# A change to a kernel

A Trainium2 kernel in Tile. Each change is traced through the code before it is run; then its result is given, and at the end why.

## The inputs

From the reference program:

~~~python
D_MODEL = 1024
BATCH = 1
SEQ = 256
DEPTH = 2
ATT_HEADS = 8
ATT_HEAD_DIM = 64
ATT_WIDTH = ATT_HEADS * ATT_HEAD_DIM
POOL_GROUPS = 4
POOL_GROUP_DIM = 64
POOL_WIDTH = POOL_GROUPS * POOL_GROUP_DIM
POOL_WINDOWS = (2, 4, 8, 16)
HGRN_HEADS = 4
HGRN_KEY_DIM = 64
HGRN_VAL_DIM = 64
HGRN_WIDTH = HGRN_HEADS * HGRN_KEY_DIM
MIX_WIDTH = ATT_WIDTH + POOL_WIDTH + HGRN_HEADS * HGRN_VAL_DIM
DILATED_GROUPS = ((128, 1), (512, 4), (2048, 16))
NUM_BUCKETS = 32
MAX_DISTANCE = 1024
HGRN_CHUNK = 64
D_FF = 2816
IN_SPLITS = (ATT_WIDTH, ATT_WIDTH, ATT_WIDTH, POOL_WIDTH,
             HGRN_WIDTH, HGRN_HEADS * HGRN_VAL_DIM, HGRN_WIDTH, HGRN_WIDTH,
             HGRN_HEADS * HGRN_VAL_DIM)
IN_COLS = sum(IN_SPLITS)
EPS = 1e-6
NEG = -1e30
kernel_name = "hybrid_dilated_pool_hgrn2_encoder"
_drawn_inputs = setup_inputs
def setup_inputs(seed: int = 0) -> dict:
    key = jax.random.key(seed)
    ks = jax.random.split(key, 20)
    nrm = lambda k, shape, sc: jax.random.normal(k, shape, jnp.float32) * sc
    return {
        "x": nrm(ks[0], (BATCH, SEQ, D_MODEL), 1.0),
        "ffn1_norm": 1.0 + nrm(ks[1], (DEPTH, D_MODEL), 0.1),
        "ffn1_w_gate": nrm(ks[2], (DEPTH, D_MODEL, D_FF), D_MODEL ** -0.5),
        "ffn1_w_up": nrm(ks[3], (DEPTH, D_MODEL, D_FF), D_MODEL ** -0.5),
        "ffn1_w_down": nrm(ks[4], (DEPTH, D_FF, D_MODEL), D_FF ** -0.5),
        "mix_norm": 1.0 + nrm(ks[5], (DEPTH, D_MODEL), 0.1),
        "w_in": nrm(ks[6], (DEPTH, D_MODEL, IN_COLS), D_MODEL ** -0.5),
        "q_norm": 1.0 + nrm(ks[7], (DEPTH, ATT_HEADS, ATT_HEAD_DIM), 0.1),
        "k_norm": 1.0 + nrm(ks[8], (DEPTH, ATT_HEADS, ATT_HEAD_DIM), 0.1),
        "rel_bias": nrm(ks[9], (NUM_BUCKETS, ATT_HEADS), 0.5),
        "pool_w": nrm(ks[10], (DEPTH, POOL_GROUPS, POOL_GROUP_DIM, POOL_GROUP_DIM), POOL_GROUP_DIM ** -0.5),
        "pool_scale": 1.0 + nrm(ks[11], (DEPTH, POOL_WIDTH), 0.1),
        "hgrn_lb_logits": nrm(ks[12], (2, DEPTH, HGRN_WIDTH), 1.0),
        "hgrn_norm": 1.0 + nrm(ks[13], (DEPTH, HGRN_VAL_DIM), 0.1),
        "w_out": nrm(ks[14], (DEPTH, MIX_WIDTH, D_MODEL), MIX_WIDTH ** -0.5),
        "ffn2_norm": 1.0 + nrm(ks[15], (DEPTH, D_MODEL), 0.1),
        "ffn2_w_gate": nrm(ks[16], (DEPTH, D_MODEL, D_FF), D_MODEL ** -0.5),
        "ffn2_w_up": nrm(ks[17], (DEPTH, D_MODEL, D_FF), D_MODEL ** -0.5),
        "ffn2_w_down": nrm(ks[18], (DEPTH, D_FF, D_MODEL), D_FF ** -0.5),
    }
def setup_inputs(seed=0):
    import zlib
    import numpy as np
    out = dict(_drawn_inputs(seed))
    spreads = {}
    factors = {'q_norm': 4.349, 'k_norm': 4.621}
    for name, (base, spread) in spreads.items():
        noise = np.random.default_rng([zlib.crc32(name.encode()), seed]).standard_normal(out[name].shape)
        drawn = base * np.exp(spread * noise) if base else spread * noise
        out[name] = __import__('jax').numpy.asarray(drawn.astype(out[name].dtype))
    for name, factor in factors.items():
        out[name] = (out[name] * factor).astype(out[name].dtype)
    return out
~~~

## The kernel

This version passes the check below.

~~~python
from contextlib import ExitStack, nullcontext
import numpy as np
import concourse.bass as bass
import concourse.tile as tile
from concourse import mybir
F32 = mybir.dt.float32
F32R = mybir.dt.float32r
U8 = mybir.dt.uint8
AF = mybir.ActivationFunctionType
ALU = mybir.AluOpType
PSUM = bass.MemoryType.PSUM
DRAM = bass.MemoryType.DRAM
P = 128
D = 1024
T = 256
KC = D // P
DFF = 2816
NB = DFF // 256
DEPTH = 2
EPS = 1e-6
NEG = -1e30
LEVELS = (1, 2, 4, 8, 16)
C_GAIN = 0
C_QG = 48
C_KG = 56
C_PS = 64
C_HN = 68
C_LB = 70
C_PW = 78
N_PRM = C_PW + 512
K_ID = 0
K_BO = 128
N_CST = 256
HALF = 1024
IN_NAMES = ("hq", "q", "k", "zh", "hg", "v")
OUT_NAMES = ("pool", "a0", "rec", "a1")
WIDE = ("q", "k", "zh", "v")
IN_STEPS = [(nm, c) for nm in IN_NAMES for c in range(4 if nm in WIDE else 2)]
ORDER = (
    (
        "c:0 ga c:1 gb c:2 uv c:3 c:4 mm:0 c:5 put:0 mm:1 up:2 ns:q c:6 put:1 c:7 mm:2 up:4 c:8 put:2 nq:0 nq:1 c:9 mm:4 up:8 ns:k put:4 "
        "c:10 c:11 mm:8 up:16 put:8 c:12 nk:0 nk:1 c:13 sc:0 mm:16 up:32 put:16 c:14 sc:1 mm:32 up:64 put:32 band "
        "c:15 sc:2 tr:0 tr:1 mm:64 up:128 put:64 c:16 sc:3 tr:2 tr:3 mm:128 put:128 join c:17 tr:4 tr:5 pool c:18 rec rn1 tr:6 "
        "c:19 rn2 tr:7 o:pool pv:0 pv:1 o:a0 pv:2 pv:3 o:rec o:a1 "
    ),
    (
        "c:0 ga c:1 gb c:2 uv c:3 c:4 c:5 mm:0 ns:q put:0 c:6 mm:1 up:2 put:1 c:7 c:8 nq:0 nq:1 mm:2 up:4 put:2 c:9 ns:k mm:4 up:8 put:4 "
        "c:10 c:11 mm:8 up:16 put:8 c:12 nk:0 nk:1 c:13 mm:16 up:32 put:16 c:14 sc:0 mm:32 up:64 put:32 band "
        "c:15 sc:1 mm:64 up:128 put:64 tr:0 c:16 sc:2 tr:1 tr:2 mm:128 put:128 join c:17 sc:3 tr:3 tr:4 pool c:18 rec rn1 tr:5 "
        "c:19 rn2 tr:6 tr:7 o:pool pv:0 pv:1 o:a0 pv:2 pv:3 o:rec o:a1 "
    ),
)
LOOK = 4
FIRST = 400
T2 = 16
FFN_HALVES = 6 * NB
IN_HALVES = 24
OUT_HALVES = 8
N_HALVES = DEPTH * (2 * FFN_HALVES + IN_HALVES + OUT_HALVES)
class Trunk:
    def __init__(self, ctx, tc, x_in, wall, prm_in, rel_in, cst_in, cst2_in, msk_in, band_in, y_out):
        self.tc, self.nc = tc, tc.nc
        self.wall, self.y_out = wall, y_out
        nc = self.nc
        pool = lambda name, bufs=1, **k: ctx.enter_context(tc.tile_pool(name=name, bufs=bufs, **k))
        self.cp = pool("const")
        self.stg = pool("stage", 4)
        self.whl = pool("whl", LOOK + 1)
        self.xp = pool("xp")
        self.wk = pool("wk", 2)
        self.mx = pool("mx")
        self.pg = pool("pg", 4, space=PSUM)
        self.py = pool("py", 4, space=PSUM)
        self.dr = pool("dr", space=DRAM)
        self.stage_t, self.split_t = {}, {}
        self.n_dma = 0
        self.n_split = 0
        self.cur = 0
        self.pending = self.then = None
        self.look = LOOK
        self.x = self.cp.tile([P, 2, D], F32, name="x")
        self.prm = self.cp.tile([P, N_PRM], F32, name="prm")
        self.cst = self.cp.tile([P, N_CST], F32, name="cst")
        self.msk = self.cp.tile([P, 2 * len(LEVELS), 64], U8, name="msk")
        self.ones = self.cp.tile([P, P], F32, name="ones")
        self.bias = self.cp.tile([P, 2, 8, T], F32, name="bias")
        self.lbc = self.cp.tile([P, 3, 4], F32, name="lbc")
        self.band = self.cp.tile([P, 4, 2, T], F32, name="band")
        self.qgs = self.cp.tile([P, 8], F32, name="qgs")
        xr = x_in.rearrange("p (t d) -> p t d", t=2)
        self.ident = self.cst[:, K_ID:K_ID + P]
        nc.scalar.dma_start(self.ident, cst_in[:, K_ID:K_ID + P])
        nc.scalar.dma_start(self.prm[:, 0:C_PW], prm_in[:, 0:C_PW])
        w0 = self.stage_t[0] = self.stg.tile([P, HALF], F32, tag="stage", name="stage")
        self.n_dma = 1
        for dh in range(2):
            s = slice(dh * 512, dh * 512 + 512)
            for tt in range(2):
                nc.sync.dma_start(self.x[:, tt, s], xr[:, tt, s])
            if dh == 0:
                for j in range(2):
                    q = slice(j * HALF // 2, (j + 1) * HALF // 2)
                    nc.sync.dma_start(w0[:, q], wall[0][:, q])
        self.feed_dma(2)
        self.prm_in, self.cst_in = prm_in, cst_in
        self.bones = self.cp.tile([P, P], F32R, name="bones")
        cols = self.cp.tile([P, 4], F32, name="cols")
        self.eps, self.one = (cols[:, n:n + 1] for n in range(2))
        nc.vector.memset(self.eps, EPS)
        nc.vector.memset(self.one, 1.0)
        nc.vector.memset(self.ones, 1.0)
        self.rel_in, self.cst2_in, self.msk_in, self.band_in = rel_in, cst2_in, msk_in, band_in
    def feed_dma(self, upto):
        nc = self.nc
        while self.n_dma <= min(upto, N_HALVES - 1):
            t = self.stg.tile([P, HALF], F32, tag="stage", name="stage")
            nc.sync.dma_start(t, self.wall[self.n_dma])
            self.stage_t[self.n_dma] = t
            self.n_dma += 1
    def feed_split(self, upto):
        while self.n_split <= min(upto, N_HALVES - 1):
            self.split_part(self.n_split, 0, HALF)
            self.n_split += 1
    def split_part(self, i, c0, c1):
        nc = self.nc
        self.feed_dma(i)
        if c0 == 0:
            self.split_t[i] = (self.whl.tile([P, HALF], F32R, tag="hi", name="whi"),
                               self.whl.tile([P, HALF], F32R, tag="lo", name="wlo"))
        (hi, lo), st, s = self.split_t[i], self.stage_t[i], slice(c0, c1)
        nc.scalar.activation(hi[:, s], st[:, s], AF.Copy)
        nc.vector.tensor_tensor(lo[:, s], st[:, s], hi[:, s].bitcast(F32), op=ALU.subtract)
    def ahead(self, i):
        self.feed_dma(i + LOOK + 4)
        self.feed_split(i + self.look)
    def mm3(self, out, wh, wl, ah, al, start, stop):
        nc = self.nc
        nc.tensor.matmul(out, lhsT=wh, rhs=ah, start=start, stop=False, skip_group_check=True)
        nc.tensor.matmul(out, lhsT=wh, rhs=al, start=False, stop=False, skip_group_check=True)
        nc.tensor.matmul(out, lhsT=wl, rhs=ah, start=False, stop=stop, skip_group_check=True)
    def mm3t(self, out, ah, al, wh, wl, start, stop):
        nc = self.nc
        nc.tensor.matmul(out, lhsT=ah, rhs=wh, start=start, stop=False, skip_group_check=True)
        nc.tensor.matmul(out, lhsT=ah, rhs=wl, start=False, stop=False, skip_group_check=True)
        nc.tensor.matmul(out, lhsT=al, rhs=wh, start=False, stop=stop, skip_group_check=True)
    def half(self, i, n):
        hi, lo = self.split_t[i]
        v = lambda t: t.rearrange("p (k c) -> p k c", k=n)
        return v(hi), v(lo)
    def late_turn(self):
        if self.pending is not None:
            self.pending()
            self.pending = None
            self.look = min(self.look + 1, LOOK)
    def gate_up(self, i0, gu, mid=None):
        for q in range(4):
            if q == 1:
                self.late_turn()
            if q == 2 and mid is not None:
                mid()
            if q == 3 and self.then is not None:
                self.then()
                self.then, self.look = None, LOOK
            self.ahead(i0 + q)
            wh, wl = self.half(i0 + q, 2)
            for tt in range(2):
                s = slice(tt * P, tt * P + P)
                for kk in range(2):
                    k = 2 * q + kk
                    self.mm3t(gu[tt], self.xh[:, k, s], self.xl[:, k, s], wh[:, kk, :], wl[:, kk, :],
                              start=(k == 0), stop=(k == KC - 1))
    def proj_pair(self, i0, accs, mid=None):
        self.ahead(i0)
        ws = [self.half(i0 + n, KC) for n in range(4)]
        order = [(kc, n) for kc in range(4) for n in range(4)] + [(kc, n) for n in range(4) for kc in range(4, KC)]
        for kc, n in order:
            if (kc, n) == (2, 0):
                self.late_turn()
            if (kc, n) == (KC - 1, 1) and mid is not None:
                mid()
            wh, wl = ws[n]
            self.mm3(accs[n // 2][:, n % 2, :], wh[:, kc, :], wl[:, kc, :], self.xh[:, kc, :], self.xl[:, kc, :],
                     start=(kc == 0 and n % 2 == 0), stop=(kc == KC - 1 and n % 2 == 1))
    def proj_half(self, i, acc, c):
        self.ahead(i)
        wh, wl = self.half(i, KC)
        for kc in range(KC):
            self.mm3(acc[:, c, :], wh[:, kc, :], wl[:, kc, :], self.xh[:, kc, :], self.xl[:, kc, :],
                     start=(kc == 0 and c == 0), stop=(kc == KC - 1 and c == 1))
    def wide_half(self, i, accs, c):
        self.ahead(i)
        wh, wl = self.half(i, 2)
        for tt in range(2):
            s = slice(tt * P, tt * P + P)
            for kk in range(2):
                k = 2 * c + kk
                self.mm3t(accs[tt], self.xh[:, k, s], self.xl[:, k, s], wh[:, kk, :], wl[:, kk, :],
                          start=(k == 0), stop=(k == KC - 1))
    def down(self, i, ys, ah, al, first, last, mid=None, post=None):
        for dh in range(2):
            self.ahead(i + dh)
            wh, wl = self.half(i + dh, 2)
            for tt in range(2):
                s = slice(tt * P, tt * P + P)
                for f in range(2):
                    self.mm3t(ys[2 * dh + tt], ah[:, f, s], al[:, f, s], wh[:, f, :], wl[:, f, :],
                              start=(first and f == 0), stop=(last and f == 1))
                if post is not None:
                    post(dh, tt)
            if dh == 0 and mid is not None:
                mid()
    def t2(self, name, dt=F32):
        return self.wk.tile([P, 2, T], dt, tag="t2", name=name, bufs=T2)
    def split(self, src):
        hi, lo = self.t2("hi", F32R), self.t2("lo", F32R)
        self.nc.scalar.activation(hi, src, AF.Copy)
        self.nc.vector.tensor_tensor(lo, src, hi.bitcast(F32), op=ALU.subtract)
        return hi, lo
    def new_xt(self):
        self.xh = self.xp.tile([P, KC, T], F32R, tag="xh", name="xh")
        self.xl = self.xp.tile([P, KC, T], F32R, tag="xl", name="xl")
        self.ss = self.wk.tile([P, 64], F32, tag="ss", name="ss", bufs=2)[:, 0:4]
        self.xps = {}
    def parts(self, stage, k, src):
        nc = self.nc
        g = self.prm[:, C_GAIN + stage * 8 + k:C_GAIN + stage * 8 + k + 1]
        nc.scalar.activation(self.xh[:, k, :], src, AF.Copy, scale=g)
        nc.vector.scalar_tensor_tensor(self.xl[:, k, :], src, g, self.xh[:, k, :].bitcast(F32),
                                       op0=ALU.mult, op1=ALU.subtract)
    def squares(self, stage, dh, tt):
        nc = self.nc
        sq = self.t2("sq").rearrange("p a t -> p (a t)")
        n = 2 * dh + tt
        nc.scalar.activation(sq, self.x[:, tt, dh * 512:dh * 512 + 512], AF.Square, accum_out=self.ss[:, n:n + 1])
        if n == 3 and stage % 3 != 2:
            self.tables = self.tc.keep_in_program_order(
                nc.scalar.preload_act_table_set("natural_log_exp_and_others"))
    def turn(self, stage, dh, tt):
        nc = self.nc
        for j in range(4):
            k = 4 * dh + j
            if tt == 0 and j % 2 == 0:
                self.xps[k // 2] = self.pg.tile([P, 2, T], F32, tag="g", name="xps")
            nc.tensor.transpose(self.xps[k // 2][:, j % 2, tt * P:tt * P + P], self.x[:, tt, k * P:k * P + P], self.ident)
        if tt == 1:
            for k in range(4 * dh, 4 * dh + 4):
                self.parts(stage, k, self.xps[k // 2][:, k % 2, :])
    def rms(self, rows=False):
        nc = self.nc
        rc = self.rc = self.wk.tile([P, 2], F32, tag="rc", name="rc", bufs=2)
        nc.vector.tensor_tensor(rc, self.ss[:, 0:2], self.ss[:, 2:4], op=ALU.add)
        with self.tc.issue_after(self.tables.ins):
            nc.scalar.activation(rc, rc, AF.Ln, scale=1.0 / D, bias=self.eps)
        nc.scalar.activation(rc, rc, AF.Exp, scale=-0.5)
        if rows:
            dg = self.wk.tile([P, 2, P], F32, tag="dg", name="dg", bufs=1)
            for tt in range(2):
                nc.vector.tensor_scalar(dg[:, tt, :], self.ident, rc[:, tt:tt + 1], None, op0=ALU.mult)
            ps = self.pg.tile([P, 512], F32, tag="g", name="rps")
            nc.tensor.matmul(ps[:, 0:T], lhsT=self.ones, rhs=dg.rearrange("p a t -> p (a t)"), start=True, stop=True)
            self.r = self.wk.tile([P, T], F32, tag="r", name="r", bufs=1)
            nc.scalar.activation(self.r, ps[:, 0:T], AF.Copy)
    def rb(self):
        return self.r[:, None, :].to_broadcast([P, 2, T])
    def ffn(self, stage, post):
        nc = self.nc
        i0 = self.cur
        seq = []
        for b in range(NB):
            seq += [("g", b), ("g+", b)]
            if b:
                seq.append(("d", b - 1))
        seq.append(("d", NB - 1))
        idx = {s: i0 + 2 * n for n, s in enumerate(seq)}
        hs = {}
        ys = None
        for b in range(NB):
            if b == 3 and stage == 0:
                self.setup_loads(silu)
            if b == 6 and stage == 0:
                self.setup()
            gu = [self.pg.tile([P, 512], F32, tag="g", name="gu") for _ in range(2)]
            self.gate_up(idx["g", b], gu, mid=turn if b == 1 else None)
            if b == 0:
                self.rms()
            g2 = self.t2("g2")
            h = self.t2("h")
            for tt in range(2):
                r = self.rc[:, tt:tt + 1]
                silu = nc.scalar.activation(g2[:, tt, :], gu[tt][:, 0:256], AF.Silu, scale=r)
                nc.vector.scalar_tensor_tensor(h[:, tt, :], gu[tt][:, 256:512], r, g2[:, tt, :], op0=ALU.mult, op1=ALU.mult)
            def turn(h=h, b=b):
                hp = self.pg.tile([P, 2, T], F32, tag="g", name="hp")
                for f in range(2):
                    for tt in range(2):
                        nc.tensor.transpose(hp[:, f, tt * P:tt * P + P], h[:, tt, f * P:f * P + P], self.ident)
                hs[b] = self.split(hp)
            if b == 0:
                ys = [self.py.tile([P, 512], F32, tag="y", name="ya") for _ in range(4)]
            else:
                self.down(idx["d", b - 1], ys, *hs[b - 1], first=(b == 1), last=False, mid=turn)
        nxt = self.xt_hook(stage)
        nxt()
        self.down(idx["d", NB - 1], ys, *hs[NB - 1], first=False, last=True,
                  post=lambda dh, tt: self.add(ys[2 * dh + tt], 0.5, dh, tt, post))
        self.cur = i0 + FFN_HALVES
    def xt_hook(self, stage):
        return self.new_xt if stage < 5 else (lambda: None)
    def add(self, y, by, dh, tt, post):
        s = self.x[:, tt, dh * 512:dh * 512 + 512]
        self.nc.vector.scalar_tensor_tensor(s, y, by, s, op0=ALU.mult, op1=ALU.add)
        post(dh, tt)
    def to_stage(self, stage):
        def post(dh, tt):
            self.squares(stage, dh, tt)
            self.late_turn()
            self.pending = lambda: self.turn(stage, dh, tt)
        return post
    def out_part(self, dh, tt):
        yr = self.y_out.rearrange("p (t d) -> p t d", t=2)
        s = slice(dh * 512, dh * 512 + 512)
        self.nc.sync.dma_start(yr[:, tt, s], self.x[:, tt, s])
    def setup_loads(self, after):
        nc = self.nc
        cst2 = self.mx.tile([32, 1024], F32, tag="dw", name="cst2", bufs=2)
        rel = self.mx.tile([32, 8], F32, tag="rel", name="rel")
        mskf = self.mx.tile([P, 2 * len(LEVELS), 64], F32, tag="Kp", name="mskf")
        with self.tc.issue_after(after.ins):
            nc.scalar.dma_start(cst2, self.cst2_in)
            nc.scalar.dma_start(rel, self.rel_in)
            nc.scalar.dma_start(self.cst[:, K_BO:], self.cst_in[:, K_BO:])
            nc.scalar.dma_start(self.prm[:, C_PW:], self.prm_in[:, C_PW:])
            nc.scalar.dma_start(mskf, self.msk_in.rearrange("p (l c) -> p l c", c=64))
            nc.scalar.dma_start(self.band, self.band_in.rearrange("p (g s t) -> p g s t", g=4, s=2))
        self.later = cst2, rel, mskf
    def setup(self):
        nc = self.nc
        cst2, rel, mskf = self.later
        nc.vector.tensor_copy(self.msk, mskf)
        nc.vector.tensor_copy(self.bones, self.cst[:, K_BO:K_BO + P])
        ps = self.pg.tile([P, 512], F32, tag="g", name="bps")
        nc.tensor.matmul(ps[0:8, :], lhsT=rel, rhs=cst2[:, 0:512], start=True, stop=True)
        brow = self.mx.tile([8, 512], F32, tag="dw", name="brow", bufs=2)
        nc.vector.scalar_tensor_tensor(brow, ps[0:8, :], -1.0, cst2[0:8, 512:1024], op0=ALU.mult, op1=ALU.subtract)
        dr = self.dr.tile([8, 512], F32, name="drow")
        nc.gpsimd.dma_start(dr, brow)
        skew = self.dr.tile([P, 8, 512], F32, name="skew")
        a, b = dr[:, :], skew[:, :, :]
        nc.gpsimd.dma_start(skew, bass.AP(tensor=a.tensor, offset=a.offset, ap=[[0, P], [512, 8], [1, 512]]))
        for qt in range(2):
            src = bass.AP(tensor=b.tensor, offset=b.offset + 255 - 128 * qt, ap=[[8 * 512 - 1, P], [512, 8], [1, 256]])
            nc.gpsimd.dma_start(self.bias[:, qt], src)
        nc.vector.scalar_tensor_tensor(self.qgs, self.prm[:, C_QG:C_QG + 8], -0.125, self.prm[:, C_KG:C_KG + 8],
                                       op0=ALU.mult, op1=ALU.mult)
    def lower_bounds(self):
        nc = self.nc
        l0 = self.prm[:, C_LB:C_LB + 4]
        l1 = self.prm[:, C_LB + 4:C_LB + 8]
        tl = lambda n: self.mx.tile([P, 4], F32, tag="lb" + n, name="lb" + n)
        m, e0, e1, s, lb, z = (tl(n) for n in ("m", "e0", "e1", "s", "lb", "z"))
        nc.vector.tensor_tensor(m, l0, l1, op=ALU.max)
        nc.vector.tensor_tensor(e0, l0, m, op=ALU.subtract)
        nc.vector.tensor_tensor(e1, l1, m, op=ALU.subtract)
        with self.tc.issue_after(self.tables.ins):
            nc.scalar.activation(e0, e0, AF.Exp)
            nc.scalar.activation(e1, e1, AF.Exp)
        nc.vector.tensor_tensor(s, e0, e1, op=ALU.add)
        nc.vector.reciprocal(s, s)
        nc.vector.tensor_tensor(e0, e0, s, op=ALU.mult)
        nc.vector.tensor_tensor(e1, e1, s, op=ALU.mult)
        nc.vector.tensor_tensor(lb, e0, e1, op=ALU.add)
        nc.vector.tensor_tensor(lb, lb, e0, op=ALU.subtract)
        nc.vector.tensor_scalar(e1, lb, -1.0, 1.0, op0=ALU.mult, op1=ALU.add)
        nc.vector.tensor_copy(self.lbc[:, 0, :], lb)
        nc.vector.tensor_copy(self.lbc[:, 2, :], e1)
        nc.vector.tensor_scalar(z, e1, 0.0, NEG, op0=ALU.is_le, op1=ALU.mult)
        nc.vector.tensor_scalar(e1, e1, 2.0 ** -40, None, op0=ALU.max)
        nc.scalar.activation(e1, e1, AF.Ln)
        nc.vector.tensor_tensor(self.lbc[:, 1, :], e1, z, op=ALU.add)
    def mixer(self, l):
        nc = self.nc
        mx, pg, py = self.mx, self.pg, self.py
        i0 = self.cur
        o0 = i0 + IN_HALVES
        V = {}
        def tl(tag, shape, dt=F32, **k):
            return mx.tile(shape, dt, tag=tag, name=tag, **k)
        def bank(name):
            return pg.tile([P, 2, T], F32, tag="g", name=name)
        def gates_evac(ga, gb):
            fl = V["fl"] = tl("dw", [P, 4, T], bufs=2)
            nc.vector.tensor_tensor(fl[:, 0:2, :], ga, self.rb(), op=ALU.mult)
            nc.vector.tensor_tensor(fl[:, 2:4, :], gb, self.rb(), op=ALU.mult)
        def gates_a():
            fl = V["fl"]
            ta = V["ta"] = tl("dw", [P, 4, T], bufs=2)
            nc.scalar.activation(ta, fl, AF.Abs)
            nc.scalar.activation(ta, ta, AF.Exp, scale=-1.0)
            nc.scalar.activation(ta, ta, AF.Ln, bias=self.one)
            nc.vector.scalar_tensor_tensor(ta, fl, 0.0, ta, op0=ALU.min, op1=ALU.subtract)
        def gates_b():
            fl, ls = V["fl"], V["ta"]
            k = V["k"] = tl("k", [P, 4, T])
            nc.vector.tensor_tensor(k, ls, fl, op=ALU.subtract)
            f = tl("dw", [P, 4, T], bufs=2)
            nc.scalar.activation(f, ls, AF.Exp)
            if l == 0:
                nc.scalar.activation(k, k, AF.Exp)
            else:
                for h in range(4):
                    nc.scalar.activation(k[:, h, :], k[:, h, :], AF.Exp, bias=self.lbc[:, 1, h:h + 1])
                    nc.vector.tensor_scalar(f[:, h, :], f[:, h, :], self.lbc[:, 2, h:h + 1], self.lbc[:, 0, h:h + 1],
                                            op0=ALU.mult, op1=ALU.add)
            V["tot", 1] = f.rearrange("p h t -> p (h t)")
        def hq_evac(acc):
            q = V["q"] = tl("q", [P, 4, T])
            r = self.r[0:64, None, 0:T].to_broadcast([64, 2, T])
            r2 = self.r[64:128, None, 0:T].to_broadcast([64, 2, T])
            nc.vector.tensor_tensor(q[0:64, 0:4:2, :], acc[0:64], r, op=ALU.mult)
            nc.vector.tensor_tensor(q[64:128, 1:4:2, :], acc[64:128], r2, op=ALU.mult)
            nc.scalar.activation(q[64:128, 0:4:2, :], q[0:64, 0:4:2, :], AF.Copy)
            nc.scalar.activation(q[0:64, 1:4:2, :], q[64:128, 1:4:2, :], AF.Copy)
        def lev_init():
            q, k, f = V["q"], V["k"], V["tot", 1].rearrange("p (h t) -> p h t", h=4)
            U = V["U"] = tl("U", [P, 4, T])
            W = V["W"] = tl("W", [P, 4, T])
            a, b = slice(0, 64), slice(64, 128)
            nc.scalar.activation(W[a], k[a], AF.Copy)
            nc.scalar.activation(U[b], k[b], AF.Copy)
            nc.vector.tensor_tensor(U[a], q[a], f[a], op=ALU.mult)
            nc.vector.tensor_tensor(W[b], q[b], f[b], op=ALU.mult)
            V["tots"] = tl("dw", [P, 4 * T], bufs=2)
        def lev_up(m):
            n = 2 * T // m
            o = 4 * T - 4 * n
            old = V["tot", m // 2].rearrange("p (n c) -> p n c", c=2)
            for nm, c in (("U", 1), ("W", 0)):
                t = V[nm].rearrange("p h t -> p (h t)").rearrange("p (n c) -> p n c", c=m)[:, :, c * m // 2:(c + 1) * m // 2]
                nc.vector.tensor_tensor(t, t, old[:, :, 1 - c:2 - c].to_broadcast([P, 4 * T // m, m // 2]), op=ALU.mult)
            if m < 128:
                new = V["tot", m] = V["tots"][:, o:o + 2 * n]
                nc.vector.tensor_tensor(new[:, :, None], old[:, :, 0:1], old[:, :, 1:2], op=ALU.mult)
        def lev_mm(m):
            if m == 0:
                ps = V["ps", m] = [py.tile([P, 512], F32, tag="y", name="lev")]
            else:
                ps = V["ps", m] = [py.tile([P, 512], F32, tag="y", name="lev") for _ in range(2)]
                U, W = V["U"], V["W"]
                dirs = ((slice(0, 64), W, U), (slice(64, 128), U, W))
            for hb in range(8):
                h, b = divmod(hb, 2)
                if m < 64:
                    for d in range(1 if m == 0 else 2):
                        for e in range(2):
                            s = slice(b * P + e * 64, b * P + e * 64 + 64)
                            a, c = (V["k"][:, h, s], V["q"][:, h, s]) if m == 0 else \
                                (dirs[d][1][dirs[d][0], h, s], dirs[d][2][dirs[d][0], h, s])
                            nc.tensor.matmul(ps[d][e * 64:e * 64 + 64, hb * 64:hb * 64 + 64], lhsT=a, rhs=c,
                                             start=(hb == 0), stop=(hb == 7), skip_group_check=True)
                    continue
                for d in range(2):
                    p, K, Q = dirs[d]
                    if m == 64:
                        s, t = (slice(b * P + e * 64, b * P + e * 64 + 64) for e in (d, 1 - d))
                        nc.tensor.matmul(ps[d][p, hb * 64:hb * 64 + 64], lhsT=K[p, h, s], rhs=Q[p, h, t],
                                         start=(hb == 0), stop=(hb == 7), skip_group_check=True)
                    elif b == 0:
                        s, t = (slice(e * P, e * P + P) for e in (d, 1 - d))
                        nc.tensor.matmul(ps[d][:, h * P:h * P + P], lhsT=K[p, h, s], rhs=Q[p, h, t],
                                         start=(h == 0), stop=(h == 3), skip_group_check=True)
        def lev_put(m):
            ps = V["ps", m]
            f = lambda t: t.rearrange("p a b -> p (a b)")
            v = lambda t: t.rearrange("p (a b) -> p a b", b=64)
            if m == 0:
                V["A"] = tl("A", [P, 8, 64])
                nc.scalar.activation(f(V["A"]), ps[0], AF.Copy)
            elif m < 32:
                for d in range(2):
                    n = 2 * LEVELS.index(m) + d
                    nc.vector.copy_predicated(V["A"], self.msk[:, n, None, :].to_broadcast([P, 8, 64]), v(ps[d]))
            elif m == 32:
                for d in range(2):
                    for e in range(2):
                        p, c = slice(e * 64 + d * 32, e * 64 + d * 32 + 32), slice((1 - d) * 32, (1 - d) * 32 + 32)
                        nc.scalar.activation(V["A"][p, :, c], v(ps[d])[p, :, c], AF.Copy)
            elif m == 64:
                V["Ad"] = tl("Ad", [P, 8, P])
                for d in range(2):
                    p, c = slice(d * 64, d * 64 + 64), slice((1 - d) * 64, (1 - d) * 64 + 64)
                    nc.scalar.activation(V["Ad"][p, :, c], v(ps[d])[p], AF.Copy)
            else:
                V["Ao"] = tl("Kp", [P, 8, P])
                for d in range(2):
                    nc.scalar.activation(f(V["Ao"][:, 4 * d:4 * d + 4]), ps[d], AF.Copy)
        def lev_join():
            for e in range(2):
                p = slice(e * 64, e * 64 + 64)
                nc.vector.tensor_copy(V["Ad"][p, :, p], V["A"][p])
        def rec_mm():
            ops = V["ops"] = bank("ops")
            vh = V["vh"]
            for hp in range(2):
                for e in range(2):
                    h = 2 * hp + e
                    for tb in range(2):
                        for n, sb in enumerate((tb, 1 - tb)):
                            A = V["Ad"][:, 2 * h + tb, :] if sb == tb else V["Ao"][:, 4 * sb + h, :]
                            nc.tensor.matmul(ops[e * 64:e * 64 + 64, hp, tb * P:tb * P + P],
                                             lhsT=vh[:, sb, h * 64:h * 64 + 64], rhs=A,
                                             start=(hp == 0 and tb == 0 and n == 0),
                                             stop=(hp == 1 and tb == 1 and n == 1), skip_group_check=True)
        def head_rs(sq, tag):
            ps = pg.tile([P, 512], F32, tag="g", name="hss")
            f = lambda t: t.rearrange("p a t -> p (a t)")
            hi, lo = sq
            nc.tensor.matmul(ps, lhsT=self.bones, rhs=f(hi), start=True, stop=False)
            nc.tensor.matmul(ps, lhsT=self.bones, rhs=f(lo), start=False, stop=True)
            rs = self.t2(tag)
            rf = rs.rearrange("p a t -> p (a t)")
            nc.scalar.activation(rf, ps, AF.Ln, scale=1.0 / 64, bias=self.eps)
            nc.scalar.activation(rf, rf, AF.Exp, scale=-0.5)
            return rs
        def rec_squares():
            sq = self.t2("sq")
            nc.scalar.activation(sq, V["ops"], AF.Square)
            V["osq"] = self.split(sq)
        def rec_norm():
            ops = V["ops"]
            rs = head_rs(V["osq"], "rrs")
            nc.vector.tensor_tensor(rs, rs, ops, op=ALU.mult)
            nc.vector.scalar_tensor_tensor(rs, rs, self.prm[:, C_HN + l:C_HN + l + 1], V["hg"],
                                           op0=ALU.mult, op1=ALU.mult)
            V["yrec"] = self.split(rs)
        def hg_evac(acc):
            hg = V["hg"] = tl("hg", [P, 2, T])
            t = self.t2("hgt")
            nc.vector.tensor_tensor(hg, acc, self.rb(), op=ALU.mult)
            nc.scalar.activation(t, hg, AF.Abs)
            nc.scalar.activation(t, t, AF.Exp, scale=-1.0)
            nc.scalar.activation(t, t, AF.Ln, bias=self.one)
            nc.vector.scalar_tensor_tensor(t, hg, 0.0, t, op0=ALU.min, op1=ALU.subtract)
            nc.scalar.activation(t, t, AF.Exp)
            nc.vector.tensor_tensor(hg, hg, t, op=ALU.mult)
        def qk_evac(which, accs):
            ss = V["ss" + which] = tl("hs", [P, 2, 8], bufs=2)
            for tt in range(2):
                z = V["z" + which, tt] = self.t2("z" + which).rearrange("p a t -> p (a t)")
                nc.scalar.activation(z, accs[tt], AF.Copy, scale=self.rc[:, tt:tt + 1])
                sq = self.t2("sq").rearrange("p a t -> p (a t)")
                nc.scalar.activation(sq, z, AF.Square)
                nc.vector.tensor_reduce(ss[:, tt, :], sq.rearrange("p (h c) -> p h c", c=64), axis=mybir.AxisListType.X, op=ALU.add)
            nc.scalar.activation(ss, ss, AF.Ln, scale=1.0 / 64, bias=self.eps)
            nc.scalar.activation(ss, ss, AF.Exp, scale=-0.5)
        def qk_scale(which):
            for tt in range(2):
                z = V["z" + which, tt].rearrange("p (h c) -> p h c", c=64)
                nc.vector.tensor_tensor(z, z, V["ss" + which][:, tt, :, None].to_broadcast([P, 8, 64]), op=ALU.mult)
        def qk_turn(which, j):
            H, L = (V[nm + which] if j else V.setdefault(nm + which, tl(nm + which, [P, 4, T], F32R)) for nm in "HL")
            tp = bank("tp")
            for n in range(2):
                for tt in range(2):
                    c = (2 * j + n) * P
                    nc.tensor.transpose(tp[:, n, tt * P:tt * P + P], V["z" + which, tt][:, c:c + P], self.ident)
            s = slice(2 * j, 2 * j + 2)
            if which == "k":
                nc.scalar.activation(H[:, s, :], tp, AF.Copy)
                nc.vector.tensor_tensor(L[:, s, :], tp, H[:, s, :].bitcast(F32), op=ALU.subtract)
                return
            for n in range(2):
                i = 2 * j + n
                g = self.qgs[:, 4 * l + i:4 * l + i + 1]
                nc.scalar.activation(H[:, i, :], tp[:, n, :], AF.Copy, scale=g)
                nc.vector.scalar_tensor_tensor(L[:, i, :], tp[:, n, :], g, H[:, i, :].bitcast(F32),
                                               op0=ALU.mult, op1=ALU.subtract)
        def tok_evac(dst, accs):
            for tt in range(2):
                nc.scalar.activation(dst[:, tt, :], accs[tt], AF.Copy, scale=self.rc[:, tt:tt + 1])
        def att_scores(hp):
            sc = [bank("sc") for _ in range(2)]
            for qt in range(2):
                s = slice(qt * P, qt * P + P)
                for n, (a, b) in enumerate(("HH", "HL", "LH")):
                    for e in range(2):
                        p = slice(e * 64, e * 64 + 64)
                        nc.tensor.matmul(sc[e][:, qt, :], lhsT=V[a + "q"][p, hp, s], rhs=V[b + "k"][p, hp, :],
                                         start=(qt == 0 and n == 0), stop=(qt == 1 and n == 2), skip_group_check=True)
            for e in range(2):
                softmax(2 * hp + e, sc[e])
        def softmax(h, sc):
            pt = V["P", h] = self.t2("P")
            st = tl("st", [P, 8], bufs=3)
            for qt in range(2):
                nc.vector.tensor_tensor_reduce(pt[:, qt, :], sc[:, qt, :], self.bias[:, qt, h, :], scale=1.0,
                                               scalar=3.0e38, op0=ALU.add, op1=ALU.min, accum_out=st[:, qt:qt + 1])
            for qt in range(2):
                nc.scalar.activation(pt[:, qt, :], pt[:, qt, :], AF.Exp, scale=-1.0, bias=st[:, qt:qt + 1],
                                     accum_out=st[:, 4 + qt:5 + qt])
            nc.vector.reciprocal(st[:, 6:8], st[:, 4:6])
            for qt in range(2):
                nc.vector.tensor_scalar(pt[:, qt, :], pt[:, qt, :], st[:, 6 + qt:7 + qt], None, op0=ALU.mult)
        def att_tr(h):
            pt = V["P", h]
            tp = py.tile([P, 2, T], F32, tag="y", name="tp")
            for kt in range(2):
                for qt in range(2):
                    nc.tensor.transpose(tp[:, kt, qt * P:qt * P + P], pt[:, qt, kt * P:kt * P + P], self.ident)
            pT = V["PT", h] = self.t2("PT")
            nc.scalar.activation(pT, tp, AF.Copy)
        def att_pv(hp):
            va = V["va"]
            if hp % 2 == 0:
                V["pv"] = bank("pv")
            pv = V["pv"]
            for kt in range(2):
                for e in range(2):
                    h = 2 * hp + e
                    nc.tensor.matmul(pv[e * 64:e * 64 + 64, hp % 2, :], lhsT=va[:, kt, h * 64:h * 64 + 64],
                                     rhs=V["PT", h][:, kt, :], start=(kt == 0 and hp % 2 == 0),
                                     stop=(kt == 1 and hp % 2 == 1), skip_group_check=True)
            if hp % 2 == 1:
                V["yatt", hp // 2] = self.split(pv)
        def pool_band():
            ps = bank("pbs")
            for j in range(2):
                for st in range(2):
                    for e in range(2):
                        g = 2 * j + e
                        nc.tensor.matmul(ps[e * 64:e * 64 + 64, j, :], lhsT=V["uh"][:, st, g * 64:g * 64 + 64],
                                         rhs=self.band[:, g, st, :], start=(j == 0 and st == 0), stop=(j == 1 and st == 1),
                                         skip_group_check=True)
            pm = V["pm"] = tl("pm", [P, 2, T])
            nc.scalar.activation(pm, ps, AF.Copy)
        def pool_out():
            ps = bank("pps")
            for n in range(2):
                c = C_PW + (2 * l + n) * P
                nc.tensor.matmul(ps[:, n, :], lhsT=self.prm[:, c:c + P], rhs=V["pm"][:, n, :], start=(n == 0),
                                 stop=(n == 1), skip_group_check=True)
            yh, yl = V["ypool"] = self.t2("yh", F32R), self.t2("yl", F32R)
            for n in range(2):
                sc = self.prm[:, C_PS + 2 * l + n:C_PS + 2 * l + n + 1]
                nc.scalar.activation(yh[:, n, :], ps[:, n, :], AF.Copy, scale=sc)
                nc.vector.scalar_tensor_tensor(yl[:, n, :], ps[:, n, :], sc, yh[:, n, :].bitcast(F32),
                                               op0=ALU.mult, op1=ALU.subtract)
        ga, gb = bank("ga"), bank("gb")
        self.proj_pair(i0, (ga, gb), mid=lambda: self.rms(rows=True))
        gates_evac(ga, gb)
        if l == 0:
            self.lower_bounds()
        V["va"] = tl("va", [P, 2, 512])
        V["uh"] = tl("uh", [P, 2, 512])
        V["vh"] = V["uh"][:, :, T:]
        ev = {
            "hq": hq_evac, "hg": hg_evac,
            "q": lambda a: qk_evac("q", a), "k": lambda a: qk_evac("k", a), "v": lambda a: tok_evac(V["va"], a),
            "zh": lambda a: tok_evac(V["uh"], a),
        }
        acc = {}
        def take(n):
            nm, c = IN_STEPS[n]
            wide = nm in WIDE
            if c == 0:
                acc[nm] = [pg.tile([P, 512], F32, tag="g", name=nm) for _ in range(2)] if wide else bank(nm)
            (self.wide_half if wide else self.proj_half)(i0 + 4 + n, acc[nm], c)
            if c == (3 if wide else 1):
                ev[nm](acc[nm])
        ys = []
        def out(nm):
            n = OUT_NAMES.index(nm)
            if n == 0:
                ys.extend(py.tile([P, 512], F32, tag="y", name="wo") for _ in range(4))
            src = V["yatt", int(nm[1])] if nm[0] == "a" else V["y" + nm]
            last = n == len(OUT_NAMES) - 1
            if last:
                self.new_xt()
            post = lambda dh, tt: self.add(ys[2 * dh + tt], 1.0, dh, tt, self.to_stage(3 * l + 2))
            self.down(o0 + 2 * n, ys, *src, first=n == 0, last=last, post=post if last else None)
        do = {
            "c": take, "ga": gates_a, "gb": gates_b, "uv": lev_init, "up": lev_up, "mm": lev_mm,
            "put": lev_put, "join": lev_join, "band": pool_band, "pool": pool_out, "ns": qk_scale, "nq": lambda j: qk_turn("q", j),
            "nk": lambda j: qk_turn("k", j), "sc": att_scores, "tr": att_tr, "pv": att_pv, "rec": rec_mm,
            "rn1": rec_squares, "rn2": rec_norm, "o": out,
        }
        for step in ORDER[l].split():
            nm, _, arg = step.partition(":")
            with self.tc.high_priority(offset=FIRST) if nm in ("ga", "gb", "uv", "up") else nullcontext():
                do[nm](*([int(arg) if arg.isdigit() else arg] if arg else []))
        self.cur = o0 + OUT_HALVES
    def body(self):
        nc = self.nc
        self.new_xt()
        idle = self.pg.tile([P, 512], F32, tag="g", name="idle")
        for _ in range(12):
            self.nc.tensor.matmul(idle[:, 0:P], lhsT=self.ones, rhs=self.ones, start=True, stop=True)
        for j in range(2):
            self.split_part(0, j * HALF // 2, (j + 1) * HALF // 2)
        self.n_split = 1
        for tt in range(2):
            self.turn(0, 0, tt)
        self.feed_dma(5)
        def second():
            for tt in range(2):
                self.turn(0, 1, tt)
        def sums():
            for dh in range(2):
                for tt in range(2):
                    self.squares(0, dh, tt)
        self.pending, self.then, self.look = second, sums, 0
        for l in range(DEPTH):
            self.ffn(3 * l, self.to_stage(3 * l + 1))
            self.mixer(l)
            self.ffn(3 * l + 2, self.to_stage(3 * l + 3) if l + 1 < DEPTH else self.out_part)
def trunk_kernel(tc, *aps):
    with ExitStack() as ctx:
        ctx.enter_context(tc.manual_schedule(engines={mybir.EngineType.SP, mybir.EngineType.PE}))
        Trunk(ctx, tc, *aps).body()
def _cols(w):
    n = w.shape[1] // P
    return w.reshape(KC, P, n, P).transpose(2, 1, 0, 3).reshape(n, P, HALF)
def _wides(w):
    return w.reshape(4, 2, P, 512).transpose(0, 2, 1, 3).reshape(4, P, HALF)
def _pairs(g, u):
    v = lambda w: w.reshape(4, 2, P, NB, 256).transpose(3, 0, 2, 1, 4)
    return np.concatenate([v(g), v(u)], axis=-1).reshape(4 * NB, P, HALF)
def _rows(w):
    n = w.shape[0] // 256
    return w.reshape(n, 2, P, 2, 512).transpose(0, 3, 2, 1, 4).reshape(2 * n, P, HALF)
def _in_order():
    a = np.arange
    part = lambda o: a(o, o + 256)
    ff, fb = part(2304), part(2560)
    gates = np.concatenate([np.concatenate([ff[64 * h:64 * h + 64], fb[64 * h:64 * h + 64]]) for h in range(4)])
    cols = dict(q=a(0, 512), k=a(512, 1024), v=a(1024, 1536), zh=np.concatenate([part(1536), part(2048)]), hq=part(1792), hg=part(2816))
    return [("gates", gates)] + [(n, cols[n]) for n in IN_NAMES]
def _out_order():
    a = np.arange
    rows = dict(a0=a(0, 256), a1=a(256, 512), pool=a(512, 768), rec=a(768, 1024))
    return np.concatenate([rows[n] for n in OUT_NAMES])
def _pack(inp):
    wall = np.empty((N_HALVES, P, HALF), np.float32)
    n = 0
    def put(a):
        nonlocal n
        wall[n:n + len(a)] = a
        n += len(a)
    for l in range(DEPTH):
        for part in ("ffn1", "mix", "ffn2"):
            if part == "mix":
                for nm, cols in _in_order():
                    put((_wides if nm in WIDE else _cols)(inp["w_in"][l][:, cols]))
                put(_rows(inp["w_out"][l][_out_order()]))
                continue
            gu = _pairs(inp[part + "_w_gate"][l], inp[part + "_w_up"][l])
            d = _rows(inp[part + "_w_down"][l])
            for b in range(NB):
                put(gu[4 * b:4 * b + 4])
                if b:
                    put(d[2 * b - 2:2 * b])
            put(d[2 * NB - 2:])
    prm = np.zeros((P, N_PRM), np.float32)
    for l in range(DEPTH):
        for s, nm in enumerate(("ffn1_norm", "mix_norm", "ffn2_norm")):
            c = C_GAIN + (3 * l + s) * 8
            prm[:, c:c + 8] = inp[nm][l].reshape(8, P).T
        prm[:, C_QG + 4 * l:C_QG + 4 * l + 4] = inp["q_norm"][l].reshape(4, P).T
        prm[:, C_KG + 4 * l:C_KG + 4 * l + 4] = inp["k_norm"][l].reshape(4, P).T
        prm[:, C_PS + 2 * l:C_PS + 2 * l + 2] = inp["pool_scale"][l].reshape(2, P).T
        prm[0:64, C_HN + l] = inp["hgrn_norm"][l]
        prm[64:128, C_HN + l] = inp["hgrn_norm"][l]
        for h in range(4):
            prm[0:64, C_LB + 4 * l + h] = inp["hgrn_lb_logits"][0, l, 64 * h:64 * h + 64]
            prm[64:128, C_LB + 4 * l + h] = inp["hgrn_lb_logits"][1, l, 64 * h:64 * h + 64]
        for n_ in range(2):
            c = C_PW + (2 * l + n_) * P
            prm[0:64, c:c + 64] = inp["pool_w"][l, 2 * n_]
            prm[64:128, c + 64:c + 128] = inp["pool_w"][l, 2 * n_ + 1]
    x = np.ascontiguousarray(inp["x"][0].reshape(2, P, D).transpose(1, 0, 2).reshape(P, 2 * D))
    return x, wall, prm
def _constants():
    cst = np.zeros((P, N_CST), np.float32)
    cst[:, K_ID:K_ID + P] = np.eye(P)
    cst[0:64, K_BO:K_BO + 64] = 1.0
    cst[64:128, K_BO + 64:K_BO + 128] = 1.0
    t, s = np.arange(T)[None, :], np.arange(T)[:, None]
    band = np.zeros((P, 4, 2, T), np.float32)
    for g, win in enumerate((2, 4, 8, 16)):
        lo, hi = np.clip(t - win // 2, 0, T), np.clip(t + win - win // 2, 0, T)
        w = ((s >= lo) & (s < hi)) / (hi - lo) - (s == t)
        band[:, g] = w.astype(np.float32).reshape(2, P, T).transpose(1, 0, 2)
    rel = np.arange(511) - 255
    n = np.abs(rel)
    large = 8 + (np.log(np.maximum(n, 1) / 8.0) / np.log(128.0) * 8).astype(np.int64)
    buck = np.where(rel > 0, 16, 0) + np.where(n < 8, n, np.minimum(large, 15))
    cnt = (n <= 64).astype(int) + (rel % 4 == 0) + (rel % 16 == 0)
    cst2 = np.zeros((32, 1024), np.float32)
    cst2[buck, np.arange(511)] = 1.0
    cst2[:8, 512:1023] = np.where(cnt > 0, np.log(np.maximum(cnt, 1)), NEG)
    s, t = np.arange(P)[:, None] % 64, np.arange(64)[None, :]
    same = lambda m: s // (2 * m) == t // (2 * m)
    msk = np.stack([same(m) & (s // m != t // m) & ((s < t) if d == 0 else (s > t)) for m in LEVELS for d in range(2)], 1)
    return cst, cst2, msk.astype(np.float32).reshape(P, 2 * len(LEVELS) * 64), band.reshape(P, 8 * T)
def kernel(**inputs):
    import concourse.bacc as bacc
    from concourse.bass_utils import run_bass_kernel_spmd
    inp = {k: np.asarray(v) for k, v in inputs.items()}
    x, wall, prm = _pack(inp)
    cst, cst2, msk, band = _constants()
    arrays = dict(x=x, w_all=wall, params=prm, rel=np.ascontiguousarray(inp["rel_bias"]), cst=cst, cst2=cst2, msk=msk, band=band)
    nc = bacc.Bacc("TRN2", target_bir_lowering=False, num_devices=1)
    args = [nc.dram_tensor(n, a.shape, mybir.dt.from_np(a.dtype), kind="ExternalInput").ap() for n, a in arrays.items()]
    args.append(nc.dram_tensor("y_t", (P, 2 * D), F32, kind="ExternalOutput").ap())
    with tile.TileContext(nc) as tc:
        trunk_kernel(tc, *args)
    r = run_bass_kernel_spmd(nc, [arrays], core_ids=[0])
    y = r.results[0]["y_t"].reshape(P, 2, D).transpose(1, 0, 2).reshape(1, T, D)
    return np.ascontiguousarray(y)
~~~

## The check

Each version is built for the chip and then run in the instruction-level simulator with its race detector on. The run must end, and the outputs must be finite and agree with the reference within bounds. A version can fail by a data race, a semaphore race, a deadlock, NaN or inf, wrong values, a read of memory that it has not written, or a refusal by the build. The simulator fills memory that was never written with NaN and refuses most reads of bytes that still belong to an earlier tile. Tile gives a tile its slot at its first write; tiles of one tag take their slots in the order in which the code first writes them, while other ready work may be reordered; a deadlock over slots is found when the kernel is built.

## Change 1, to the kernel above

~~~diff
--- before.py
+++ after.py
@@ -33,21 +33,21 @@
 N_CST = 256
 HALF = 1024
 IN_NAMES = ("hq", "q", "k", "zh", "hg", "v")
-OUT_NAMES = ("pool", "a0", "rec", "a1")
+OUT_NAMES = ("pool", "rec", "a0", "a1")
 WIDE = ("q", "k", "zh", "v")
 IN_STEPS = [(nm, c) for nm in IN_NAMES for c in range(4 if nm in WIDE else 2)]
 ORDER = (
     (
         "c:0 ga c:1 gb c:2 uv c:3 c:4 mm:0 c:5 put:0 mm:1 up:2 ns:q c:6 put:1 c:7 mm:2 up:4 c:8 put:2 nq:0 nq:1 c:9 mm:4 up:8 ns:k put:4 "
-        "c:10 c:11 mm:8 up:16 put:8 c:12 nk:0 nk:1 c:13 sc:0 mm:16 up:32 put:16 c:14 sc:1 mm:32 up:64 put:32 band "
-        "c:15 sc:2 tr:0 tr:1 mm:64 up:128 put:64 c:16 sc:3 tr:2 tr:3 mm:128 put:128 join c:17 tr:4 tr:5 pool c:18 rec rn1 tr:6 "
-        "c:19 rn2 tr:7 o:pool pv:0 pv:1 o:a0 pv:2 pv:3 o:rec o:a1 "
+        "c:10 c:11 mm:8 up:16 put:8 c:12 nk:0 nk:1 c:13 sc:0 mm:16 up:32 put:16 c:14 mm:32 up:64 put:32 band "
+        "c:15 sc:1 tr:0 tr:1 mm:64 up:128 put:64 c:16 mm:128 put:128 join c:17 rec rn1 sc:2 tr:2 tr:3 c:18 rn2 pool tr:4 tr:5 "
+        "c:19 o:pool/0 pv:0 pv:1 sc:3 o:pool/1 o:rec/0 tr:6 tr:7 o:rec/1 pv:2 pv:3 o:a0/0 o:a0/1 o:a1/0 o:a1/1 "
     ),
     (
         "c:0 ga c:1 gb c:2 uv c:3 c:4 c:5 mm:0 ns:q put:0 c:6 mm:1 up:2 put:1 c:7 c:8 nq:0 nq:1 mm:2 up:4 put:2 c:9 ns:k mm:4 up:8 put:4 "
-        "c:10 c:11 mm:8 up:16 put:8 c:12 nk:0 nk:1 c:13 mm:16 up:32 put:16 c:14 sc:0 mm:32 up:64 put:32 band "
-        "c:15 sc:1 mm:64 up:128 put:64 tr:0 c:16 sc:2 tr:1 tr:2 mm:128 put:128 join c:17 sc:3 tr:3 tr:4 pool c:18 rec rn1 tr:5 "
-        "c:19 rn2 tr:6 tr:7 o:pool pv:0 pv:1 o:a0 pv:2 pv:3 o:rec o:a1 "
+        "c:10 c:11 mm:8 up:16 put:8 c:12 nk:0 nk:1 c:13 mm:16 up:32 put:16 c:14 mm:32 up:64 put:32 sc:0 band "
+        "c:15 mm:64 up:128 put:64 sc:1 c:16 mm:128 put:128 join tr:0 tr:1 c:17 rec rn1 sc:2 tr:2 c:18 rn2 pool tr:3 tr:4 "
+        "c:19 tr:5 o:pool/0 pv:0 pv:1 sc:3 o:pool/1 o:rec/0 tr:6 tr:7 o:rec/1 pv:2 pv:3 o:a0/0 o:a0/1 o:a1/0 o:a1/1 "
     ),
 )
 LOOK = 4
@@ -196,8 +196,8 @@
                 k = 2 * c + kk
                 self.mm3t(accs[tt], self.xh[:, k, s], self.xl[:, k, s], wh[:, kk, :], wl[:, kk, :],
                           start=(k == 0), stop=(k == KC - 1))
-    def down(self, i, ys, ah, al, first, last, mid=None, post=None):
-        for dh in range(2):
+    def down(self, i, ys, ah, al, first, last, mid=None, post=None, dhs=(0, 1)):
+        for dh in dhs:
             self.ahead(i + dh)
             wh, wl = self.half(i + dh, 2)
             for tt in range(2):
@@ -602,7 +602,7 @@
                 nc.vector.tensor_scalar(pt[:, qt, :], pt[:, qt, :], st[:, 6 + qt:7 + qt], None, op0=ALU.mult)
         def att_tr(h):
             pt = V["P", h]
-            tp = py.tile([P, 2, T], F32, tag="y", name="tp")
+            tp = bank("tp") if ys else py.tile([P, 2, T], F32, tag="y", name="tp")
             for kt in range(2):
                 for qt in range(2):
                     nc.tensor.transpose(tp[:, kt, qt * P:qt * P + P], pt[:, qt, kt * P:kt * P + P], self.ident)
@@ -667,16 +667,17 @@
             if c == (3 if wide else 1):
                 ev[nm](acc[nm])
         ys = []
-        def out(nm):
-            n = OUT_NAMES.index(nm)
-            if n == 0:
+        def out(part):
+            nm, dh = part.split("/")
+            n, dh = OUT_NAMES.index(nm), int(dh)
+            if n == 0 and dh == 0:
                 ys.extend(py.tile([P, 512], F32, tag="y", name="wo") for _ in range(4))
             src = V["yatt", int(nm[1])] if nm[0] == "a" else V["y" + nm]
             last = n == len(OUT_NAMES) - 1
-            if last:
+            if last and dh == 0:
                 self.new_xt()
             post = lambda dh, tt: self.add(ys[2 * dh + tt], 1.0, dh, tt, self.to_stage(3 * l + 2))
-            self.down(o0 + 2 * n, ys, *src, first=n == 0, last=last, post=post if last else None)
+            self.down(o0 + 2 * n, ys, *src, first=n == 0, last=last, post=post if last else None, dhs=(dh,))
         do = {
             "c": take, "ga": gates_a, "gb": gates_b, "uv": lev_init, "up": lev_up, "mm": lev_mm,
             "put": lev_put, "join": lev_join, "band": pool_band, "pool": pool_out, "ns": qk_scale, "nq": lambda j: qk_turn("q", j),
~~~

### Trace

1. The hunks in diff order.
 - `OUT_NAMES` becomes ("pool", "rec", "a0", "a1"). It touches the row packing of `w_out` and the weight halves o0..o0+7.
 - Both `ORDER` strings change. Issue positions move for `sc`, `tr`, `pool`, `rec`, `rn1`, `rn2`, `pv` and `o`, which touches PSUM tags "g" (pool `pg`, 4 slots) and "y" (pool `py`, 4 slots), and SBUF tag "t2" (16 slots).
 - `down` gains `dhs=(0, 1)`: loop range, weight halves i+dh, accumulators ys[2*dh+tt].
 - `att_tr` picks `bank("tp")` (tag "g") when `ys` is non-empty, else a "y" tile.
 - `out` takes "name/dh", creates `ys` only at n=0, dh=0, calls `new_xt` only at the last name with dh=0, and passes `dhs=(dh,)`.

2. `OUT_NAMES`: does the packed weight order still match consumption? `_out_order` concatenates `rows[n] for n in OUT_NAMES`, and `out` uses `n = OUT_NAMES.index(nm)` with half o0+2n+dh. Issued order is pool/0, pool/1, rec/0, rec/1, a0/0, a0/1, a1/0, a1/1, giving halves o0, o0+1, ..., o0+7 without a gap. `self.ahead(i + dh)` advances one half at a time. With LOOK+1 = 5 slots in `whl`, splitting half i+4 reuses the slot of half i-1, whose matmuls are earlier. Closed by the index expression.

3. Parsing: does "o:pool/0" reach `out` as text? `step.partition(":")` gives arg "pool/0", `arg.isdigit()` is false, so the string is passed. `part.split("/")` gives ("pool", "0"). For the default `dhs=(0, 1)`, the FFN callers keep their loop. Closed.

4. `out` state: `ys` is created by pool/0 and holds all four "y" slots until the `add` after a1. Its first matmul into ys[0], ys[1] has start at pool/0, into ys[2], ys[3] at pool/1, since `first=n == 0` covers both halves. Stop falls in a1 for each. `new_xt` runs once, at a1/0, after c:19 has made its last read of the old `xh`. The inner `post` lambda has its own dh, tt, so the outer dh is not mixed in. Closed.

5. `att_tr`: `ys` is a local of `mixer` assigned before the step loop runs, so the closure finds it. With "y" full, a "y" tile in tr:6 would wait for the projection to end, and `bank("tp")` avoids that. Both forms are [P, 2, T] F32, 2 KiB, one PSUM bank, the size the Trainium skill's PSUM page gives for a bank. The operand is legal for transpose and for the ScalarE copy. Demand on "g" has to be counted.

6. Data readiness in the tail: `rec` reads `V["vh"]` (a view of `uh`, written when c:13 evacuates zh), `Ad` (put:64 and join) and `Ao` (put:128). All are issued before c:17's `rec`. `rn2` reads `V["hg"]`, evacuated at c:15. `pv:0` reads `va`, evacuated at c:19, and PT of heads 0 and 1, from tr:0 and tr:1. `o:rec` follows `rn2`. No producer is missing.

7. "g" slots, layer 0, up to c:16. The index map is hq 0-1, q 2-5, k 6-9, zh 10-13, hg 14-15, v 16-19. At c:13 zh completes and its two banks are evacuated. sc:0 takes two banks and softmax frees them. c:14 takes one for hg, held to c:15; `band` takes one for pbs, freed by its copy. At c:15 hg is evacuated; sc:1 takes two, freed by softmax. tr:0 and tr:1 take "y" since `ys` is empty. At c:16 `acc["v"]` takes two banks. Those two are live until c:19, because `ev["v"]` runs only at c == 3. Demand up to here is at most 4.

8. "g" slots at c:17 onward, layer 0: "c:17 rec rn1 sc:2 tr:2 tr:3 c:18 rn2".
 - Live: v0, v1 (2).
 - `rec`: `ops = V["ops"] = bank("ops")`, tag "g" (3). The reads of `ops` are the Square in `rn1` and, last, `nc.vector.tensor_tensor(rs, rs, ops, op=ALU.mult)` in `rec_norm`, which is rn2. So `rn1` does not free it.
 - `sc:2`: `sc = [bank("sc") for _ in range(2)]` asks for slots 4 and 5 of 4.

9. Can the second score bank obtain a slot? The candidates are:
 - v0 and v1: freed by `tok_evac` after the c:19 matmuls. PE is named in `tc.manual_schedule(engines={SP, PE})`, so its instructions follow the written order; c:18 and c:19 are after sc:2.
 - ops: freed after rn2, whose `head_rs` first takes another "g" tile, `hss`, and issues PE matmuls. Both the tag order (hss is first written after the sc tiles) and the PE order put that after sc:2.
 - sc[0]: freed by the softmax add of head 4, which needs the stop matmul at qt=1, n=2, e=0. The loop nests e innermost: `for n ...: for e in range(2)`. The order is sc[0], sc[1], sc[0], sc[1], ... The first write of sc[1] is the second matmul of the group, ahead of ten more, among them the five that finish sc[0].
 So matmul number 2 of sc:2 waits for a slot, and each of the four holders is released only through a later PE instruction. That is a cycle.

10. Would another pool or an early release break it? `py` has its own tag "y", which `bank` never uses. The high-priority context covers only ga, gb, uv and up. The old order placed sc:3 right after c:16, before `rec`: v0, v1 and two scores made exactly 4; `ops` came at c:18 with no score bank after it. The old rn2 came after c:19, so hss could take a released v slot. The peak was 4, and the new peak is 5.

11. Layer 1: "c:17 rec rn1 sc:2 tr:2 c:18 rn2" has the same sequence, v0, v1, ops, sc[0], sc[1], and the same fifth tile. It would stop in the same place if layer 0 did not stop first.

12. Later places in layer 0. After c:19 evacuates v, pv:0 and pv:1 share one bank, then sc:3 takes two, then tr:6 and tr:7 one at a time: within 4. The "t2" count also grows, since split outputs yrec and ypool live alongside PT tiles; that does not change the finding in step 9.

13. Weighing: weight order, parsing, accumulation flags and data producers all close. The fault in step 9 does not depend on timing: five "g" tiles must be live together in four slots, with PE in written order. Nothing wrong is computed before that, and the builder resolves slots before any simulation. The forecast is a deadlock over PSUM slots found at build, at sc:2 of the first mixer.

Verdict before the run: it deadlocks (chance of passing: 3 in 100).

### Result

The version deadlocked.

~~~text
DeadlockException: Deadlock detected!
Tile whi_2805 (needed by I-2807, InstActivation from kernel.py::131) is waiting for a slot of tag 'hi' of pool 'whl' (bufs=5); all of that tag's slots are held by whi_2440, whi_2522, whi_2632, whi_2665, whi_2752.
Tile sc_2705 (needed by I-2707, InstMatmult from kernel.py::587) is waiting for a slot of tag 'g' of pool 'pg' (bufs=4); all of that tag's slots are held by ops_2681, sc_2704, v_2628, v_2629.
Tile stage_2803 (needed by I-2804, InstDMACopy from kernel.py::117) is waiting for a slot of tag 'stage' (without tag= or offset=, a tile's tag is its name) of pool 'stage' (bufs=4); all of that tag's slots are held by stage_2520, stage_2630, stage_2663, stage_2750.
If the tiles on a line above must be live at the same time, raise bufs= for their tag or give some of them another tag.
  line 815, in kernel: with tile.TileContext(nc) as tc:
~~~

## Trying a fix

Step 9 found this fault: sc_2705 is the second score bank of sc:2, and its tag 'g' holders are v_2628, v_2629, ops_2681 and sc_2704. The whi_2805 and stage_2803 lines are the weight feed stalled behind PE. Step 11 found the same slip in layer 1.

~~~diff
--- before.py
+++ after.py
@@ -41,5 +41,5 @@
         "c:0 ga c:1 gb c:2 uv c:3 c:4 mm:0 c:5 put:0 mm:1 up:2 ns:q c:6 put:1 c:7 mm:2 up:4 c:8 put:2 nq:0 nq:1 c:9 mm:4 up:8 ns:k put:4 "
         "c:10 c:11 mm:8 up:16 put:8 c:12 nk:0 nk:1 c:13 sc:0 mm:16 up:32 put:16 c:14 mm:32 up:64 put:32 band "
-        "c:15 sc:1 tr:0 tr:1 mm:64 up:128 put:64 c:16 mm:128 put:128 join c:17 rec rn1 sc:2 tr:2 tr:3 c:18 rn2 pool tr:4 tr:5 "
+        "c:15 sc:1 tr:0 tr:1 mm:64 up:128 put:64 c:16 mm:128 put:128 join c:17 sc:2 rec rn1 tr:2 tr:3 c:18 rn2 pool tr:4 tr:5 "
         "c:19 o:pool/0 pv:0 pv:1 sc:3 o:pool/1 o:rec/0 tr:6 tr:7 o:rec/1 pv:2 pv:3 o:a0/0 o:a0/1 o:a1/0 o:a1/1 "
     ),
@@ -47,5 +47,5 @@
         "c:0 ga c:1 gb c:2 uv c:3 c:4 c:5 mm:0 ns:q put:0 c:6 mm:1 up:2 put:1 c:7 c:8 nq:0 nq:1 mm:2 up:4 put:2 c:9 ns:k mm:4 up:8 put:4 "
         "c:10 c:11 mm:8 up:16 put:8 c:12 nk:0 nk:1 c:13 mm:16 up:32 put:16 c:14 mm:32 up:64 put:32 sc:0 band "
-        "c:15 mm:64 up:128 put:64 sc:1 c:16 mm:128 put:128 join tr:0 tr:1 c:17 rec rn1 sc:2 tr:2 c:18 rn2 pool tr:3 tr:4 "
+        "c:15 mm:64 up:128 put:64 sc:1 c:16 mm:128 put:128 join tr:0 tr:1 c:17 sc:2 rec rn1 tr:2 c:18 rn2 pool tr:3 tr:4 "
         "c:19 tr:5 o:pool/0 pv:0 pv:1 sc:3 o:pool/1 o:rec/0 tr:6 tr:7 o:rec/1 pv:2 pv:3 o:a0/0 o:a0/1 o:a1/0 o:a1/1 "
     ),
~~~

With sc:2 ahead of rec, v0, v1 and two score banks fill the four slots; softmax then frees the score banks without later PE work. ops takes one and hss the other, and pool follows once one of these is read. The scores' t2 tiles now precede the rec squares; about twelve to fourteen of sixteen t2 slots are the later peak. After c:19 the v banks are free for pv and sc:3. A hidden slot cycle in the split tail is the remaining, small risk. Chance of passing: 90 in 100.

The patched version passed the check.

The pass confirms that four "g" slots suffice with `sc:2` ahead of `rec` in both layers; neither hunk was tested alone, and the patched version was not run on a chip. The patch cures the fault. It gives up issuing `rec` and `rn1` ahead of the third pair of scores, while `rec` stays before `sc:3`. Placing `sc:2` after `rn2` would also fit the count, untried.

## Why change 1 failed

A tile waiting for a slot can be helped only by a release that does not depend on work ordered after it. The build's message shows the slots exhausted; `tc.manual_schedule`, which names PE, fixes the order that closes the cycle. Before the change every `sc` came before `rec`, so no score bank was requested while `ops` was held.

On a chip. The build stops while the instructions are being ordered, so no program exists and nothing reaches a chip.

The trace in hindsight. Step 9 decided it: the four holders and the blocked second score bank match the message, and its counts (twelve matmuls, ten after the blocked one, five of them for sc[0]) recount correctly. Step 4 is false where it says that `ys`, created by pool/0, holds all four "y" slots until the `add` after a1: a tile gets its slot at its first write, so ys[2] and ys[3] take theirs at `o:pool/1`, and ys[0] and ys[1] are last read at `o:a1/0`. Nothing turns on it, as no "y" tile is asked for between `o:pool/0` and `o:pool/1`. Step 10 describes the old order of layer 0; layer 1 had "c:17 sc:3", which also precedes `rec`. Step 12 is false where it says that the "t2" count grows: the old order too had yrec and ypool live, beside the PT tiles of all eight heads at `o:pool`, where the new order has those of six. The patched version keeps the same tail from `c:18` on and settles that its "t2" slots suffice, along with weight order, parsing and `bank("tp")`. Step 11's stop in layer 1 was not run. The waits on 'hi' and 'stage' were not foreseen.

To carry over. When steps of a hand-ordered PE stream are moved, list at each first write of a new tile the tiles of its PSUM tag still awaiting a last read. If they fill the tag's slots, check that at least one of them is released without that write or any PE instruction placed after it; the others may be released later.
